# A change to a kernel

A Trainium2 kernel in Tile. Each change is traced through the code before it is run; then its result is given, and at the end why.

## The inputs

From the reference program:

~~~python
D_MODEL = 1024
BATCH = 1
SEQ = 512
DEPTH = 2
GRID_W = 64
CTX_LEN = 256
EPS = 1e-6
HEAD_DIM = 64
D_MIX = D_MODEL
W_GROUP = D_MIX // 4
SSD_HEADS = W_GROUP // HEAD_DIM
SSD_GROUPS = 2
SSD_STATE = 64
SSD_CONV = 5
SSD_CHUNK = 128
SSD_XBC = W_GROUP + 2 * SSD_GROUPS * SSD_STATE
COLS_A = W_GROUP + SSD_XBC + 2 * SSD_HEADS
HY_CH = W_GROUP
HY_ORDER = 2
HY_SHORT = 3
HY_EMB = 33
HY_BANDS = (HY_EMB - 1) // 2
HY_FILT = 64
HY_TARGET = 1e-2
HY_FAST_PCT = 0.3
HY_SLOW_PCT = 1.5
HY_MAX_DECAY = math.log(HY_TARGET) / HY_FAST_PCT
HY_MIN_DECAY = math.log(HY_TARGET) / HY_SLOW_PCT
COLS_B = (HY_ORDER + 1) * HY_CH
ATT_HEADS = W_GROUP // HEAD_DIM
ATT_KV = 2
COLS_ATT = ATT_HEADS * HEAD_DIM + 2 * ATT_KV * HEAD_DIM
WINDOW = 128
BLOCK = 128
ROPE_THETA = 10000.0
OFF_B = COLS_A
OFF_C = OFF_B + COLS_B
OFF_D = OFF_C + COLS_ATT
D_IN = OFF_D + COLS_ATT
D_FF = 4 * D_MODEL
kernel_name = 'hybrid_parallel_groups_flow_block'
~~~

The reference program's inputs, by name, type and shape:

~~~text
x: float32 [1, 512, 1024]
c: float32 [1, 1024]
ctx: float32 [1, 256, 1024]
c_ctx: float32 [1024]
w_mod: float32 [2, 1024, 6144]
b_mod: float32 [2, 6144]
norm_mix_pre: float32 [2, 1024]
norm_mix_post: float32 [2, 1024]
norm_mlp_pre: float32 [2, 1024]
norm_mlp_post: float32 [2, 1024]
w_in: float32 [2, 1024, 2568]
w_out: float32 [2, 1024, 1024]
ssd_conv_w: float32 [2, 5, 512]
ssd_conv_b: float32 [2, 512]
ssd_a_log: float32 [2, 2, 4]
ssd_dt_bias: float32 [2, 2, 4]
ssd_d: float32 [2, 4]
ssd_norm: float32 [2, 256]
hy_conv_w: float32 [2, 3, 768]
hy_conv_b: float32 [2, 768]
hy_w1: float32 [2, 33, 64]
hy_b1: float32 [2, 64]
hy_freq1: float32 [2, 64]
hy_w2: float32 [2, 64, 64]
hy_b2: float32 [2, 64]
hy_freq2: float32 [2, 64]
hy_w3: float32 [2, 64, 1024]
hy_b3: float32 [2, 1024]
hy_bias: float32 [2, 2, 256]
attn_sink: float32 [2, 4]
q_norm: float32 [2, 64]
k_norm: float32 [2, 64]
mlp_w1: float32 [2, 1024, 4096]
mlp_w2: float32 [2, 4096, 1024]
~~~

## The kernel

This version passes the check below. Parts that the changes do not touch are left out, as marked.

~~~python
import math
from contextlib import ExitStack
import numpy as np
import concourse.bass as bass
import concourse.tile as tile
from concourse import mybir
from concourse.masks import make_identity
from concourse._compat import with_exitstack
F32 = mybir.dt.float32
F32R = mybir.dt.float32r
BF16 = mybir.dt.bfloat16
I32 = mybir.dt.int32
AF = mybir.ActivationFunctionType
ALU = mybir.AluOpType
AX = mybir.AxisListType
ADD, SUB, MUL = ALU.add, ALU.subtract, ALU.mult
D = 1024
SEQ = 512
CTX = 256
NTOK = SEQ + CTX
NT = NTOK // 128
DEPTH = 2
HD = 64
EPS = 1e-6
D_FF = 4096
GRID_W = 64
ROPE_THETA = 10000.0
HY_EMB = 33
HY_BANDS = 16
HY_TARGET = 1e-2
HY_MAX_DECAY = math.log(HY_TARGET) / 0.3
HY_MIN_DECAY = math.log(HY_TARGET) / 1.5
OFF_B, OFF_C, OFF_D = 776, 1544, 2056
WU = 264
NEG = -1.0e30
P_CW, P_CB, P_HW, P_HB, P_HBIAS = 0, 20, 24, 42, 48
P_NMIX, P_NMLP, P_BM, P_SN, P_B3 = 52, 60, 68, 100, 102
P_N = 110
R_DTB, R_AL, R_DS, R_SK, R_QN, R_KN, R_N = 0, 8, 16, 20, 24, 88, 152
def hi12(v):
    v = np.ascontiguousarray(v, np.float32)
    u = v.view(np.uint32)
    u = (u + np.uint32(0x7FF) + ((u >> np.uint32(12)) & np.uint32(1))) & np.uint32(0xFFFFF000)
    return u.view(np.float32)
def hilo(v):
    h = hi12(np.asarray(v, np.float64).astype(np.float32))
    lo = hi12((np.asarray(v, np.float64) - h).astype(np.float32))
    return h, lo
def shape_constants():
    out = {}
    for n in (SEQ, CTX):
# ... lines 52 to 56 left out
        F = np.stack([np.cos(th) + sg * np.sin(th), np.cos(th) - sg * np.sin(th)])
# ... lines 58 to 81 left out
    zs, dec = [], []
    deltas = np.abs(np.linspace(HY_MIN_DECAY, HY_MAX_DECAY, 256).astype(f32))
    for n in (SEQ, CTX):
        pos = np.arange(n, dtype=f32)
        t = np.linspace(0.0, 1.0, n).astype(f32)
# ... lines 87 to 93 left out
    col = np.tile(np.arange(GRID_W, dtype=f32), SEQ // GRID_W)
# ... lines 95 to 102 left out
    out["tri"] = tri.reshape(128, 640)
    wm = np.zeros((128, 3, 128), f32)
    wm[:, 0] = np.where(i[None, :] >= i[:, None], 0, NEG)
    wm[:, 2] = np.where(i[None, :] <= i[:, None], 0, NEG)
    out["wmask"] = wm.reshape(128, 384)
    return {k_: np.ascontiguousarray(v, np.float32) for k_, v in out.items()}
def layout(inp):
    f = {k: np.ascontiguousarray(v) for k, v in inp.items()}
    L = DEPTH
    a = {k: f[k] for k in ("w_mod", "b_mod", "norm_mix_post", "norm_mlp_post", "w_in", "w_out",
                           "mlp_w1", "mlp_w2", "hy_w2")}
    a["x"] = f["x"][0]
    a["ctx"] = f["ctx"][0]
    a["cT"] = np.ascontiguousarray(
        np.stack([f["c"][0], f["c_ctx"]]).reshape(2, 8, 128).transpose(2, 1, 0).reshape(128, 16))
    a["hw1"] = f["hy_w1"].transpose(1, 0, 2).reshape(HY_EMB, 128)
    a["hw3"] = f["hy_w3"].reshape(128, 1024)
    pp = np.zeros((L, 128, P_N), np.float32)
    def cols(v, n):
        return v.reshape(L, n, 128).transpose(0, 2, 1)
    pp[:, :, P_CW:P_CW + 20] = f["ssd_conv_w"].reshape(L, 5, 4, 128).transpose(0, 3, 2, 1).reshape(L, 128, 20)
    pp[:, :, P_CB:P_CB + 4] = cols(f["ssd_conv_b"], 4)
    pp[:, :, P_HW:P_HW + 18] = f["hy_conv_w"].reshape(L, 3, 6, 128).transpose(0, 3, 2, 1).reshape(L, 128, 18)
    pp[:, :, P_HB:P_HB + 6] = cols(f["hy_conv_b"], 6)
    pp[:, :, P_HBIAS:P_HBIAS + 4] = f["hy_bias"].reshape(L, 4, 128).transpose(0, 2, 1)
    pp[:, :, P_NMIX:P_NMIX + 8] = cols(f["norm_mix_pre"], 8)
    pp[:, :, P_NMLP:P_NMLP + 8] = cols(f["norm_mlp_pre"], 8)
    bm = f["b_mod"].reshape(L, 6, 8, 128)[:, [0, 1, 3, 4]]
    pp[:, :, P_BM:P_BM + 32] = bm.transpose(0, 3, 1, 2).reshape(L, 128, 32)
    pp[:, :, P_SN:P_SN + 2] = cols(f["ssd_norm"], 2)
    pp[:, :, P_B3:P_B3 + 8] = cols(f["hy_b3"], 8)
    a["pf"] = np.stack([f[nm].reshape(128) for nm in ("hy_b1", "hy_b2", "hy_freq1", "hy_freq2")], axis=1)
    a["pp"] = pp
    a["rows"] = np.concatenate([f["ssd_dt_bias"].reshape(L, 8), f["ssd_a_log"].reshape(L, 8), f["ssd_d"],
                                f["attn_sink"], f["q_norm"], f["k_norm"]], axis=1)
    a.update(shape_constants())
    return {k: np.ascontiguousarray(v) for k, v in a.items()}
MARKS = None
PRIO_W = 4000
PM = (3, 2, 1)
PSC = 0
QM = 0
SF = (5, 6, 8, 8)
SQA = 0
LOE = 0
W0 = (1, 2)
EN = (("dve",), ("act", "dve"), ("dve",))
W2 = (1, 1, 2, 1)
W_IN_UNITS = (("dq", [(2056, 256)]), ("dkv", [(2312, 256)]), ("cq", [(1544, 256)]), ("ckv", [(1800, 256)]),
              ("h0", [(776, 256)]), ("h1", [(1032, 256)]), ("h2", [(1288, 256)]),
              ("z", [(0, 256), (768, 8)]), ("x0", [(256, 256)]), ("x1", [(512, 256)]))
def chain(*gens):
    for g in gens:
        yield from g
def cut(x, c0, n):
    return x[0][:, c0:c0 + n] if c0 < SEQ else x[1][:, c0 - SEQ:c0 - SEQ + n]
class K:
    def __init__(self, tc, A, out, taps, ctx, nlayers=DEPTH):
        self.tc, self.nc, self.A, self.out, self.taps = tc, tc.nc, A, out, taps
        self.nl = nlayers
        P = lambda n, b, **kw: ctx.enter_context(tc.tile_pool(name=n, bufs=b, **kw))
        self.cst = P("cst", 1)
        self.lp = P("lp", 1)
        self.raw_p = P("raw", 3)
        self.wsp_p = P("wsp", 4)
        self.t2_p = P("t2", 5)
        self.sm_p = P("sm", 3)
        self.n = 0
        self.st = ""
        self.lab = "setup"
        self.slots = {}
    def weave(self, *gens):
        live = [[g, n, self.st, self.lab] for g, n in gens]
        while live:
            for e in list(live):
                self.st = e[2]
                self.mark(e[3])
                for _ in range(e[1]):
                    if next(e[0], self) is self:
                        live.remove(e)
                        break
                e[2], e[3] = self.st, self.lab
    def do(self, *gens):
        for g in gens:
            for _ in g:
                pass
    def mark(self, label):
        self.lab = label
        if MARKS is not None:
            MARKS.append((label, int(self.nc.get_next_instruction_name().split("-")[-1])))
    def nm(self, s):
        self.n += 1
        return f"{s}_{self.n}"
    def push(self, name, tags, side="left", psum=False):
        kw = dict(space=bass.MemoryType.PSUM) if psum else dict(side=side)
        pool = self.tc.alloc_tile_pool(name=self.nm(name), bufs=1, reuse_waits="tile", **kw)
        for tag, v in tags.items():
            assert tag not in self.slots, tag
            self.slots[tag] = (pool,) + v
        return pool, list(tags)
    def pop(self, h):
        h[0].release()
        for t in h[1]:
            del self.slots[t]
    def a(self, tag, shape=None, dt=None):
        pool, w, d, b = self.slots[tag]
        shape = [128] + list((shape,) if isinstance(shape, int) else shape or (w,))
        assert int(np.prod(shape[1:])) <= w, (tag, shape)
        return pool.tile(shape, dt or d, tag=tag, name=self.nm(tag), bufs=b)
    def t2(self, shape=(128, 512), dt=F32):
        return self.t2_p.tile(list(shape), dt, tag="t", name=self.nm("t"))
    def sm(self, n, dt=F32, tag="s", bufs=None):
        if n > 8:
            bufs = {"s": 4, "ry": 2}.get(tag, 1)
        return self.sm_p.tile([128, n], dt, tag=f"{self.st}{tag}{n}", name=self.nm("s"), bufs=bufs)
    def pg(self):
        return self.a("pg")
    def hi(self, dst, src, eng="act"):
        if eng == "act":
            self.nc.scalar.activation(dst, src, AF.Copy)
        else:
            self.nc.vector.tensor_copy(dst, src)
    def lo(self, dst, src, h):
        self.nc.vector.tensor_tensor(dst, src, h.bitcast(F32), SUB)
    def rsqrt(self, ms, n):
# ... lines 228 to 243 left out
    def rms_r(self, ss, n, width):
        ms = self.sm(n, F32, "ms", 4)
        self.nc.vector.tensor_scalar(ms, ss, 1.0 / width, EPS, MUL, ADD)
        return self.rsqrt(ms, n)
    def mm3(self, out, ah, al, bh, bl, first, last):
        mm = self.nc.tensor.matmul
        mm(out, ah, bh, start=first, stop=False)
        mm(out, ah, bl, start=False, stop=False)
        mm(out, al, bh, start=False, stop=last)
    def tap(self, name, ap, where=None):
        if name in self.taps:
            o = self.taps[name]
            self.nc.sync.dma_start(o if where is None else o[where], ap)
    def plan(self):
        A, U = self.A, []
        for l in range(self.nl):
            w = A["w_in"][l]
            for nm, pcs in W_IN_UNITS:
# ... lines 262 to 272 left out
        self.units = U
        self.upos = {k: i for i, (k, _) in enumerate(U)}
        self.utiles = {}
        self.unext = 0
    def mlp_order(self):
        o = [("a", 0, 0), ("a", 0, 1)]
        for f in range(1, 8):
            o += [("a", f, 0), ("b", f - 1, 0), ("b", f - 1, 1), ("a", f, 1)]
        return o + [("b", 7, 0), ("b", 7, 1)]
    def load_units(self, upto, prio=PRIO_W):
        nc = self.nc
        with self.tc.high_priority(offset=prio):
            while self.unext <= min(upto, len(self.units) - 1):
                key, halves = self.units[self.unext]
                hs = []
                for pcs in halves:
                    nk = pcs[0].shape[0] // 128
                    wd = WU if nk == 4 else 512
                    raw = self.raw_p.tile([128, nk, wd], F32, tag="r", name=self.nm("r"))
                    if key[1] == "o" and key[2] < 2:
                        sp = self.a("wx", (2, nk, wd))
                    else:
                        sp = self.wsp_p.tile([128, 2, nk, wd], F32R, tag="w", name=self.nm("w"))
                    n = 0
                    for ap in pcs:
                        w = ap.shape[1]
                        nc.sync.dma_start(raw[:, :, n:n + w], ap.rearrange("(k p) n -> p k n", p=128))
                        n += w
                    self.hi(sp[:, 0, :, :n], raw[:, :, :n])
                    self.lo(sp[:, 1, :, :n], raw[:, :, :n], sp[:, 0, :, :n])
                    hs.append(sp)
                self.utiles[key] = hs
                self.unext += 1
    def unit(self, *key, ahead=1):
        self.load_units(self.upos[key] + ahead)
        hs = self.utiles[key]
        def w(part, k, c0, n):
            return hs[k // 4][:, part, k % 4, c0:c0 + n]
        return w
    def tform(self, w, c0, XT, block):
        p = self.pg()
        mm = self.nc.tensor.matmul
        b0, bn = block
        for k in range(8):
            Xh, Xl = cut(XT[0][k], b0, bn), cut(XT[1][k], b0, bn)
            self.mm3(p[:, :bn], w(0, k, c0, 128), w(1, k, c0, 128), Xh, Xl, k == 0, k == 7)
        return p
    def nform(self, w, c0, n, XT, t, out):
        for k in range(8):
            xh, xl = cut(XT[0][k], 128 * t, 128), cut(XT[1][k], 128 * t, 128)
            self.mm3(out, xh, xl, w(0, k, c0, n), w(1, k, c0, n), k == 0, k == 7)
    def nform2(self, ws, X, t, out):
        ts = slice(128 * t, 128 * t + 128)
        for k in range(4):
            w = ws[k // 2][:, :, k % 2]
            self.mm3(out, X[k][0][:, ts], X[k][1][:, ts], w[:, 0], w[:, 1], k == 0, k == 3)
    def setup(self):
        nc, A = self.nc, self.A
        self.ident = self.cst.tile([128, 128], F32, name="ident")
        make_identity(nc, self.ident)
        self.identr = self.cst.tile([128, 128], F32R, name="identr")
        nc.vector.tensor_copy(self.identr, self.ident)
        self.cT = self.cst.tile([128, 8, 2], F32, name="cT")
        nc.sync.dma_start(self.cT.rearrange("p k c -> p (k c)"), A["cT"])
        th = self.sm(16)
        nc.scalar.activation(th, self.cT.rearrange("p k c -> p (k c)"), AF.Tanh, scale=0.5)
        ch = self.sm(16)
        nc.vector.tensor_scalar(ch, self.cT.rearrange("p k c -> p (k c)"), 0.5, None, MUL)
        self.scT = self.cst.tile([128, 8, 2], F32, name="scT")
        nc.vector.scalar_tensor_tensor(self.scT.rearrange("p k c -> p (k c)"), th, 1.0, ch, ADD, MUL)
        self.jn = self.cst.tile([128, 1024], BF16, name="jn")
        self.pp = []
        for l in range(self.nl):
            t = self.cst.tile([128, P_N], F32, name=f"pp{l}")
            nc.sync.dma_start(t, A["pp"][l])
            self.pp.append(t)
        self.tri = self.cst.tile([128, 5, 128], F32, name="tri")
        self.rope = self.cst.tile([128, 2, 4, 64], F32, name="rope")
        self.wmask = self.cst.tile([128, 384], F32R, name="wmask")
        self.rows = self.cst.tile([128, DEPTH, R_N], F32, name="rows")
        self.xd = self.tc.dram_tile([NTOK, D], F32, name="xd")
        self.us_d = [self.tc.dram_tile([6, 128, NTOK], F32, name=f"us{l}") for l in range(self.nl)]
        self.xb_d = [self.tc.dram_tile([4, 128, NTOK], F32, name=f"xb{l}") for l in range(self.nl)]
        self.sz_d = [self.tc.dram_tile([NTOK, 256], F32, name=f"sz{l}") for l in range(self.nl)]
        self.y_d = [self.tc.dram_tile([4, 128, NTOK], F32, name=f"yy{l}") for l in range(self.nl)]
        self.spec = {(l, n): self.tc.dram_tile([n // 128, 128, 1024], F32, name=f"spec{l}_{n}")
                     for l in range(self.nl) for n in ((SEQ, CTX) if l < DEPTH - 1 else (SEQ,))}
        self.mods = {}
        self.gates = {}
    def setup2(self):
        nc, A = self.nc, self.A
        nc.sync.dma_start(self.tri.rearrange("p a b -> p (a b)"), A["tri"])
        nc.sync.dma_start(self.rope.rearrange("p a b c -> p (a b c)"), A["rope"])
        nc.gpsimd.dma_start(self.wmask, A["wmask"])
        for l in range(self.nl):
            nc.sync.dma_start(self.rows[:, l, :], A["rows"][l:l + 1].to_broadcast([128, R_N]))
    def mod_section(self, l, s):
# ... lines 370 to 373 left out
        for k in range(8):
            raw = self.a("wm") if "wm" in self.slots else self.raw_p.tile([128, 1024], F32, tag="r", name=self.nm("r"))
# ... lines 376 to 388 left out
    def mod_cols(self, l, s, idx, gain=None):
# ... lines 390 to 395 left out
        o = self.lp.tile([128, 8, 2], F32, tag=f"mod{idx}", name=self.nm("mod"), bufs=2)
# ... lines 397 to 417 left out
    def gate(self, l, s, which):
        t = self.a("gt")
        self.nc.sync.dma_start(t, self.gates[l, s][which:which + 1].to_broadcast([128, 1024]))
        return t
    def pre_norm(self, xs, xrs):
        nc = self.nc
        self.st = "r"
        ss = self.sm(len(xs))
        for i, x in enumerate(xs):
            nc.scalar.activation(self.jn if xrs[i] is x else xrs[i], x, AF.Square, accum_out=ss[:, i:i + 1])
        r = self.rms_r(ss, len(xs), D)
        for i, x in enumerate(xs):
            nc.scalar.activation(xrs[i], x, AF.Copy, scale=r[:, i:i + 1])
    def new_xt(self, halves=(0, 1), need=True):
        return [[(self.a(f"xl{h}"), self.a(f"xc{h}") if need else None) for h in halves for _ in range(4)] for _ in range(2)]
    def push_xt(self, halves=(0, 1), need=True):
        tags = {}
        for h in halves:
            tags[f"xl{h}"] = (SEQ, F32R, 8)
            if need:
                tags[f"xc{h}"] = (CTX, F32R, 8)
        return self.push("xt", tags)
    def pre_pair(self, xr2, pair, XT, a, sh, eng):
        nc = self.nc
        w = 0 if pair < 2 else 1
        c0 = 256 * pair
        for kp in range(4):
            p = self.a("pn") if "pn" in self.slots else self.pg()
            for j in range(2):
                for i in range(2):
                    k = 2 * kp + j
                    nc.tensor.transpose(p[:, 256 * j + 128 * i:256 * j + 128 * i + 128],
                                        xr2[i][:, 128 * k:128 * k + 128], self.ident)
            for j in range(2):
                k = 2 * kp + j
                f = self.a("tn") if "tn" in self.slots else self.t2((128, 256))
                nc.scalar.activation(f, p[:, 256 * j:256 * j + 256], AF.Identity,
                                     scale=a[:, k, w:w + 1], bias=sh[:, k, w:w + 1])
                xh = cut(XT[0][k], c0, 256)
                self.hi(xh, f, eng[k % len(eng)])
                self.lo(cut(XT[1][k], c0, 256), f, xh)
# ... lines 459 to 475 left out
    def filter_head(self):
# ... lines 477 to 482 left out
        for i in range(2):
            dst = self.a("fh")
            for n, o in seqs:
# ... lines 486 to 488 left out
                MAGIC = 12582912.0
# ... lines 490 to 494 left out
        self.h2 = src
    def filter_tables(self, n):
        big = n == SEQ
        ts = []
        for i in range(4 if big else 1):
            t = self.a("ft")
            self.nc.gpsimd.dma_start(t, self.A["ker%d" % n][i])
            ts.append(t.rearrange("p (a b k) -> p a b k", a=2, b=2) if big else
                      t.rearrange("p (a b c k) -> p a b c k", a=2, b=2, c=2))
        return ts
    def filter_seq(self, l, n, tabs, v=""):
# ... lines 506 to 514 left out
        for o in range(2):
# ... lines 516 to 539 left out
            for cs in range(2):
                X = [self.a("fx" + v, (nb, 256)) for _ in range(2)]
# ... lines 542 to 555 left out
                for kc in range(h // 128):
# ... lines 557 to 574 left out
                    yield
    def conv(self, acc, ps, n, w, b, taps):
        nc = self.nc
        r = taps // 2
        u = self.t2()
        nc.scalar.activation(u[:, :n], ps[:, :n], AF.Copy)
        nc.scalar.activation(acc[:, :n], ps[:, :n], AF.Identity, scale=w[:, r:r + 1], bias=b)
        for j in range(taps):
            s = j - r
            if s == 0:
                continue
            t0, t1 = max(0, -s), n - max(0, s)
            nc.vector.scalar_tensor_tensor(acc[:, t0:t1], u[:, t0 + s:t1 + s], w[:, j:j + 1], acc[:, t0:t1], MUL, ADD)
    def hyena_in(self, l, XT):
        self.mark("hyena_in")
        lat, cx = (0, SEQ), (SEQ, CTX)
# ... lines 591 to 601 left out
    def hyena(self, l, n, off, YT):
# ... lines 603 to 609 left out
        def tmp(shape):
            return self.a("hf", shape) if big else self.t2((128,) + shape)
        def bank(tag):
            return self.a(tag if big else "pc")
# ... lines 614 to 616 left out
        for o in range(2):
            ft = {}
            def ftab(sg, tcx, hl, kc):
                i = kc if big else 0
                if i not in ft:
                    ft[i] = self.a("ht")
                    nc.gpsimd.dma_start(ft[i], A["fwd%d" % n][i])
                if big:
                    c0 = 512 * sg + 256 * tcx + 128 * hl
                else:
                    c0 = 512 * sg + 256 * hl + 128 * kc
                return ft[i][:, c0:c0 + 128]
# ... lines 629 to 635 left out
            X = []
# ... lines 637 to 647 left out
            def xs(sg, tcx, hl):
                c0 = 256 * (tcx if big else sg)
                return X[sg if big else 0][:, hl, c0:c0 + 256]
# ... lines 651 to 710 left out
    def ssd_in(self, l, XT):
# ... lines 712 to 715 left out
        lat, cx = (0, SEQ), (SEQ, CTX)
        pp = self.pp[l]
        w = self.unit(l, "z")
        dtr = self.lp.tile([128, NT, 8], F32, tag="dtr", name=self.nm("dtr"))
# ... lines 720 to 748 left out
    def ssd_pre(self, l, dtr):
# ... lines 750 to 754 left out
        L = lambda tag, shape: self.lp.tile(shape, F32, tag=tag, name=self.nm(tag))
# ... lines 756 to 760 left out
        nc.scalar.activation(e, e, AF.Exp, scale=-1.0)
# ... lines 762 to 779 left out
        E = L("sE", [128, 5, NT, 8])
# ... lines 781 to 792 left out
    def ssd(self, l, YT):
# ... lines 794 to 829 left out
        before = {}
# ... lines 831 to 841 left out
        for seq in (((0, 4),) if not need else ((0, 4), (4, 2))):
            t0, cnt = seq
            ss = self.lp.tile([128, 4], F32, tag="sss", name=self.nm("sss"))
            sz = {}
            for t in range(t0, t0 + cnt):
                xv = xt[t // 2][:, t % 2, 0:256]
                tk = slice(128 * t, 128 * t + 128)
                p = self.a("ps")
                nc.tensor.matmul(p[:, 0:256].rearrange("p (g i) -> p g i", g=2), bt[:, tk], ct[:, :, tk], start=True, stop=True)
                sc = self.a("sf", (2, 2, 128))
                for d in range(2):
# ... lines 853 to 855 left out
                for d in range(2):
                    for h in range(4):
                        nc.scalar.activation(xdt[:, d, h], xv[:, 64 * h:64 * h + 64], AF.Copy, scale=dt[:, t, 4 * d + h:4 * d + h + 1])
                Ms = []
                for d in range(2):
                    md = self.a("sf", (4, 128))
                    for h in range(4):
                        nc.scalar.activation(md[:, h], self.tri[:, d], AF.Copy, scale=da[:, t, 4 * d + h:4 * d + h + 1])
                    p = self.a("psd")
                    nc.tensor.matmul(p, self.strict(d), md.rearrange("p h i -> p (h i)"),
                                     start=True, stop=True)
                    nc.scalar.activation(md.rearrange("p h i -> p (h i)"), p, AF.Exp)
                    m = md.rearrange("p (g h) i -> p g h i", g=2)
                    nc.vector.tensor_tensor(m, m, sc[:, d].unsqueeze(2).to_broadcast([128, 2, 2, 128]), MUL)
                    Ms.append(m)
                py = self.a("psd")
                for hh in range(4):
                    for d in range(2):
                        nc.tensor.matmul(py[:, 64 * hh:64 * hh + 64], Ms[d][:, hh // 2, hh % 2, :], xdt[:, d, hh, :],
                                         start=d == 0, stop=d == 1)
                y = self.a("sy", (256))
                for h in range(4):
                    nc.scalar.activation(y[:, 64 * h:64 * h + 64], xv[:, 64 * h:64 * h + 64], AF.Copy, scale=rows[:, R_DS + h:R_DS + h + 1])
                nc.vector.tensor_tensor(y, py[:, 0:256], y, ADD)
                dirs = [d for d in range(2) if t != first[d]]
                po = self.a("ps")
                for d in dirs:
                    for gi in range(2):
                        c0 = 256 * d + 128 * gi
                        nc.tensor.matmul(po[:, c0:c0 + 128], ct[:, gi, tk], before[d, t], start=True, stop=True)
                yo = self.a("sf", (2, 256))
                ds = slice(4 * dirs[0], 4 * dirs[-1] + 4)
                hd = lambda a: a.rearrange("p (h d) -> p h d", d=64)[:, ds]
                nc.vector.tensor_tensor(hd(yo.rearrange("p d c -> p (d c)")), hd(po),
                                        eo[:, t, ds].unsqueeze(2).to_broadcast([128, 4 * len(dirs), 64]), MUL)
                for d in dirs:
# ... lines 892 to 894 left out
                nc.vector.scalar_tensor_tensor(sz[t], y, 0.5, sz[t], MUL, MUL)
                nc.scalar.activation(py[:, 0:256], sz[t], AF.Square, accum_out=ss[:, t - t0:t - t0 + 1])
                yield
            r = self.rms_r(ss[:, 0:cnt], cnt, 256)
            for t in range(t0, t0 + cnt):
                nc.vector.tensor_scalar(sz[t], sz[t], r[:, t - t0:t - t0 + 1], None, MUL)
            for c in range(2):
                p = self.a("psd")
                n = 128 * cnt
                for t in range(t0, t0 + cnt):
                    nc.tensor.transpose(p[:, 128 * (t - t0):128 * (t - t0) + 128], sz[t][:, 128 * c:128 * c + 128], self.ident)
                yn = self.a("sf")
                nc.vector.tensor_scalar(yn[:, :n], p[:, :n], self.pp[l][:, P_SN + c:P_SN + c + 1], None, MUL)
                yh = cut(YT[0][c], 128 * t0, n)
                self.hi(yh, yn[:, :n])
                self.lo(cut(YT[1][c], 128 * t0, n), yn[:, :n], yh)
                yield
    def strict(self, d):
        return self.tri[:, 3, :] if d == 0 else self.tri[:, 2, :]
    def qkv_in(self, l, br, XT, pre=()):
        self.mark("qkv_in")
        nc = self.nc
        need = l < DEPTH - 1
        qk = [self.a("qk", (2, 384)) for _ in range(3)]
        V = [self.a("V", (NT, 128)) for _ in range(2)]
        w = {}
        def part(nm, ts):
            if nm not in w:
                w[nm] = self.unit(l, br + nm, ahead=0 if pre else 1)
            for t in ts:
                if nm == "q" and not (t < 4 or need):
                    continue
                p = self.pg()
                self.nform(w[nm], 0, 256, XT, t, p[:, :256])
                if nm == "q":
                    nc.scalar.activation(qk[t // 2][:, t % 2, 0:256], p[:, 0:256], AF.Copy)
                    continue
                nc.scalar.activation(qk[t // 2][:, t % 2, 256:384], p[:, 0:128], AF.Copy)
                for kv in range(2):
                    pv = p[:, 128 + 64 * kv:192 + 64 * kv]
                    self.hi(V[kv][:, t, 0:64], pv)
                    self.lo(V[kv][:, t, 64:128], pv, V[kv][:, t, 0:64])
        for i, f in enumerate(pre):
            f()
            for nm in ("q", "kv"):
                part(nm, (2 * i, 2 * i + 1))
        if not pre:
            for nm in ("q", "kv"):
                part(nm, range(NT))
        return qk, V
    def qk_prep(self, l, br, qk):
# ... lines 946 to 951 left out
        if br == "d":
            ss = self.lp.tile([128, NT, 6], F32, tag="dss", name=self.nm("dss"))
            for t in range(NT):
# ... lines 955 to 957 left out
                if SQA:
                    for h in range(h0, 6):
                        nc.scalar.activation(sq[:, 64 * h:64 * h + 64], qk[t // 2][:, t % 2, 64 * h:64 * h + 64], AF.Square,
                                             accum_out=ss[:, t, h:h + 1])
                    continue
                nc.scalar.activation(sq[:, 64 * h0:384], src, AF.Square)
                nc.vector.tensor_reduce(ss[:, t, h0:6], sq[:, 64 * h0:384].rearrange("p (h d) -> p h d", d=64), AX.X, ADD)
            r = self.lp.tile([128, NT, 6], F32, tag="drr", name=self.nm("drr"))
            if need:
# ... lines 967 to 993 left out
    def qk_split(self, l, kv, qk):
# ... lines 995 to 997 left out
        QS = [self.a("QK") for _ in range(2)]
        KS = [self.a("QK") for _ in range(2)]
        for pair in range(3):
            SQ, SK = [], []
            for t in (2 * pair, 2 * pair + 1):
                src = qk[t // 2][:, t % 2]
                if t < 4 or need:
                    sq = self.a("sqk", (2, 2, 64))
                    q_ = src[:, 128 * kv:128 * kv + 128].rearrange("p (h d) -> p h d", d=64)
                    self.hi(sq[:, :, 0], q_)
                    self.lo(sq[:, :, 1], q_, sq[:, :, 0])
                    SQ.append(sq)
                sk = self.a("sqk", (2, 2, 64))
                kk = src[:, 256 + 64 * kv:320 + 64 * kv].unsqueeze(1).to_broadcast([128, 2, 64])
                self.hi(sk[:, 0], kk)
                self.lo(sk[:, 1], kk, sk[:, 0])
                SK.append(sk)
            cs = slice(256 * pair, 256 * pair + 256)
            jobs = []
            if SQ:
                jobs += [([q[:, hh] for q in SQ], QS[hh]) for hh in range(2)]
            jobs += [([k_[:, hl] for k_ in SK], KS[hl]) for hl in range(2)]
            for j in range(0, len(jobs), 2):
                p = self.a("pm")
                for jj in range(2):
                    for i in range(2):
                        nc.tensor.transpose(p[:, 256 * jj + 128 * i:256 * jj + 128 * i + 128],
                                            jobs[j + jj][0][i].bitcast(F32).rearrange("p a d -> p (a d)"), self.ident)
                nc.scalar.activation(jobs[j][1][:, cs], p[:, 0:256], AF.Copy)
                nc.vector.tensor_copy(jobs[j + 1][1][:, cs], p[:, 256:512])
        return QS, KS
    def attention(self, l, br, qk, V):
        ops = [self.qk_split(l, kv, qk) for kv in range(2)]
        for kv, (QS, KS) in enumerate(ops):
            self.attend(l, br, kv, QS, KS, V[kv], False)
            if l < DEPTH - 1:
                self.attend(l, br, kv, QS, KS, V[kv], True)
    def attend(self, l, br, kv, QS, KS, V, ctx_part):
        self.mark("attend")
        nc = self.nc
        self.st = "a"
        rows = self.rows[:, l, :]
        win = br == "c"
        qts = (4, 5) if ctx_part else (0, 1, 2, 3)
        nq = 128 * len(qts)
        q0 = 128 * qts[0]
        yt = self.a("yt")
        for hh in range(2):
            h = 2 * kv + hh
            po = self.a("po")
            for pr in range(len(qts) // 2):
                pair = qts[2 * pr:2 * pr + 2]
                Ps = {}
                for t in pair:
                    ps = self.a("ps")
                    qs = QS[hh][:, 128 * t:128 * t + 128]
                    if ctx_part:
                        segs = [(512, 512, 256)]
                    elif win:
                        b0, b1 = max(t - 1, 0), min(t + 1, 3)
                        nl = 128 * (b1 - b0 + 1)
                        segs = [(512 - nl, 128 * b0, nl), (512, 512, 256)]
                    else:
                        segs = [(0, 0, 512), (512, 512, 256)]
                    lo = segs[0][0]
                    for o, k0, kn in segs:
                        loc = win and o < 512
                        nc.tensor.matmul(ps[:, o:o + kn], qs, KS[0][:, k0:k0 + kn], start=True, stop=False)
                        nc.tensor.matmul(ps[:, o:o + kn], qs, KS[1][:, k0:k0 + kn], start=False, stop=not loc)
                        if loc:
                            m0 = 128 if t == 0 else 0
                            nc.tensor.matmul(ps[:, o:o + kn], self.identr, self.wmask[:, m0:m0 + kn], start=False, stop=True)
                    n = 768 - lo
                    mx, nm_, sm_ = self.sm(1), self.sm(1), self.sm(1)
                    nc.vector.tensor_reduce(mx, ps[:, lo:768], AX.X, ALU.max)
                    if win:
                        nc.vector.tensor_scalar(nm_, mx, 0.125, rows[:, R_SK + h:R_SK + h + 1], MUL, ALU.max)
                        nc.vector.tensor_scalar(nm_, nm_, -1.0, None, MUL)
                    else:
                        nc.vector.tensor_scalar(nm_, mx, -0.125, None, MUL)
                    P = self.a("P")
                    nc.scalar.activation(P[:, :n], ps[:, lo:768], AF.Exp, bias=nm_, scale=0.125, accum_out=sm_)
                    if win:
                        es = self.sm(1)
                        nc.scalar.activation(es, rows[:, R_SK + h:R_SK + h + 1], AF.Exp, bias=nm_)
                        nc.vector.tensor_tensor(sm_, sm_, es, ADD)
                    nc.vector.reciprocal(sm_, sm_)
                    if (t + hh) % 3 < PSC:
                        nc.scalar.activation(P[:, :n], P[:, :n], AF.Copy, scale=sm_)
                    else:
                        nc.vector.tensor_scalar(P[:, :n], P[:, :n], sm_, None, MUL)
                    Ps[t] = (P, lo, segs)
                kts = [(c, list(pair)) for c in (4, 5)]
                if not ctx_part:
                    kts += [(c, [t for t in pair if not win or abs(t - c) <= 1]) for c in range(4)]
                kts = [x for x in kts if x[1]]
                for i in range(0, len(kts), 2):
                    p = self.a("pm")
                    pt = self.a("pt", (2, 512))
                    n, cols = 0, []
                    for c, ts in kts[i:i + 2]:
                        cols.append(n)
                        for t in ts:
                            P, lo, segs = Ps[t]
                            o, k0, kn = segs[-1] if c >= 4 else segs[0]
                            col = o - lo + 128 * c - k0
                            nc.tensor.transpose(p[:, n:n + 128], P[:, col:col + 128], self.ident)
                            n += 128
                    self.hi(pt[:, 0, :n], p[:, :n])
                    self.lo(pt[:, 1, :n], p[:, :n], pt[:, 0, :n])
                    for j, (c, ts) in enumerate(kts[i:i + 2]):
                        m = 128 * len(ts)
                        qo = 128 * ts[0] - q0
                        for hl in range(2):
                            nc.tensor.matmul(po[:, qo:qo + m], V[:, c, :], pt[:, hl, cols[j]:cols[j] + m],
                                             start=i + j == 0 and hl == 0, stop=i + j == len(kts) - 1 and hl == 1)
            up = self.a("tA")
            nc.scalar.activation(up[64:128, :nq], po[64:128, :nq], AF.Copy)
            nc.vector.tensor_tensor(yt[64 * hh:64 * hh + 64, :nq], po[0:64, :nq], up[64:128, :nq], ADD)
        nc.gpsimd.dma_start(self.y_d[l][(0 if win else 2) + kv][:, q0:q0 + nq], yt[:, :nq])
    def gated_norm(self, src, dst, gate):
        nc = self.nc
        self.st = "n"
        ss = self.sm(len(src))
        for i, y in enumerate(src):
            nc.scalar.activation(self.jn if dst[i] is y else dst[i], y, AF.Square, accum_out=ss[:, i:i + 1])
        r = self.rms_r(ss, len(src), D)
        for i, y in enumerate(src):
            nc.vector.scalar_tensor_tensor(dst[i], y, r[:, i:i + 1], gate, MUL, MUL)
    def residual(self, ts, ys, xsrc, last):
        nc = self.nc
        xs = []
        for t, y in zip(ts, ys):
            x = self.a("x")
            nc.sync.dma_start(x, xsrc(t))
            nc.vector.tensor_tensor(x, x, y, ADD)
            nc.gpsimd.dma_start((self.out if last else self.xd)[128 * t:128 * t + 128], x)
            xs.append(x)
        if not last:
            self.pre_norm(xs, ys)
    def x_in(self, l, t):
        if l == 0:
            return self.A["x"][128 * t:128 * t + 128] if t < 4 else self.A["ctx"][128 * t - 512:128 * t - 384]
        return self.xd[128 * t:128 * t + 128]
    QKV_TAGS = {"qk": (768, F32, 5), "V": (768, F32R, 4)}
    def run(self):
        nc = self.nc
        self.plan()
        self.setup()
        pf = self.push("fil", {"fh": (768, F32, 2), "fw": (256, F32, 1),
                               "kd": (512, F32, 4), "ko": (512, F32, 2),
                               "fk": (512, F32, 1), "fw3": (1024, F32, 1), "dec": (512, F32, 2),
                               "ft": (1024, F32R, 4), "fx": (1024, F32R, 3)}, "right")
        pp = self.push("pp", {"pf1": (512, F32, 2), "pf2": (512, F32, 2), "pf3": (512, F32, 1),
                              "pmod": (512, F32, 1), "pg": (512, F32, 2)}, psum=True)
        fl = self.push("filL", {"kd0": (512, F32, 8), "ko0": (512, F32, 4), "fk0": (512, F32, 2), "fx0": (1024, F32R, 4), "wm": (1024, F32, 6)})
        self.filter_loads()
        tb = self.filter_tables(SEQ)
        self.filter_head()
        def pre(pair):
            self.mark("pre")
            x2 = self.wsp_p.tile([128, 2, 4 * WU], F32, tag="w", name=self.nm("w"))
            xr2 = [x2[:, i, 0:1024] for i in range(2)]
            for i in range(2):
                nc.sync.dma_start(xr2[i], self.x_in(0, 2 * pair + i))
            self.pre_norm(xr2, xr2)
            return xr2
        xr = [pre(0)]
        self.weave((chain(self.mod_cols(0, 0, 0), self.mod_cols(0, 1, 1, P_NMIX)), W0[0]),
                   (self.filter_seq(0, SEQ, tb, "0"), W0[1]))
        self.pop(fl)
        XTp = self.push_xt()
        fa = self.push("qkv", self.QKV_TAGS)
        XT = self.new_xt()
        xr += [pre(1), pre(2)]
        for pair in range(3):
            self.mark("pre")
            self.pre_pair(xr[pair], pair, XT, self.mods[0, 1], self.mods[0, 0], EN[0])
        self.load_units(1, 0)
        if self.nl > 1:
            self.do(self.filter_seq(1, SEQ, tb))
        self.do(self.filter_seq(0, CTX, self.filter_tables(CTX)))
        self.setup2()
        self.qkv = self.qkv_in(0, "d", XT)
        self.pop(pp)
        self.pop(pf)
        for l in range(self.nl):
            XT, XTp, fa = self.layer(l, XT, XTp, fa)
    def layer(self, l, XT, XTp, fa):
        nc = self.nc
        need = l < DEPTH - 1
        nt = NT if need else 4
        n = 128 * nt
        more = l + 1 < self.nl
        ra = self.push("attR", {"P": (768, F32, 4), "tA": (512, F32, 1), "tP": (384, F32, 2), "yt": (512, F32, 1),
                                "QK": (768, F32R, 8), "pt": (1024, F32R, 2), "sqk": (256, F32R, 4)}, "right")
        pp = self.push("ppA", {"ps": (1024, F32, PM[2]), "po": (512, F32, 1), "pm": (512, F32, PM[0]), "pg": (512, F32, PM[1])}, psum=True)
        for br in "dc":
            if br == "c":
                self.qkv = self.qkv_in(l, br, XT)
            qk, V = self.qkv
            self.qk_prep(l, br, qk)
            self.attention(l, br, qk, V)
        self.hyena_in(l, XT)
        self.ssd_in(l, XT)
        self.pop(ra)
        self.pop(fa)
        self.pop(XTp)
        self.pop(pp)
        yp = self.push_xt((0,), need)
        sd = self.push("ssd", {"sb": (768, F32, 1), "sc": (2 * n, F32, 1), "sx": (768, F32, 3), "st": (768, F32, 2),
                               "sf": (512, F32, SF[0] if need else SF[2]), "sy": (256, F32, 3 if need else 6), "sz": (256, F32, 4)}, "right")
        hyt = {"hz": (512, F32, 2), "hf": (512, F32, SF[1] if need else SF[3]), "ht": (1024, F32R, 3 if need else 6), "hx": (1024, F32R, 2),
               "hu": (1024, F32R, 4)}
        if need:
            hyt.update({"hzc": (256, F32, 2), "hxc": (1024, F32R, 1), "huc": (1024, F32R, 2)})
        hy = self.push("hy", hyt, "right")
        pp = self.push("ppB", {"ps": (512, F32, 1), "psd": (512, F32, 2), "ph2": (512, F32, 1 if need else 2),
                               "ph3": (512, F32, 2), "pc": (512, F32, 1), "pg": (512, F32, 1)}, psum=True)
        YT = self.new_xt((0,), need)
        self.load_units(self.upos[l, "o", 3])
        hys = [(self.hyena(l, SEQ, 0, YT), W2[0])]
        mods = [self.mod_gate(l, 2, "norm_mix_post"), self.mod_cols(l, 3, 2), self.mod_cols(l, 4, 3, P_NMLP),
                self.mod_gate(l, 5, "norm_mlp_post")]
        if need:
            hys.append((self.hyena(l, CTX, SEQ, YT), W2[3]))
        if l + 1 < self.nl:
            mods += [self.mod_cols(l + 1, 0, 0), self.mod_cols(l + 1, 1, 1, P_NMIX)]
        self.weave(*hys, (self.ssd(l, YT), W2[1]), (chain(*mods), W2[2]))
        self.pop(pp)
        self.pop(hy)
        self.pop(sd)
        yb = self.push_xt((1,), need)
        fin = self.push("fin", {"ya": (1024, F32, nt), "x": (1024, F32, 2), "gt": (1024, F32, 2 if need else 1),
                                "tn": (256, F32, 2)}, "right")
        wx = self.push("wx", {"wx": (2048, F32R, 4)}, "right")
        pn = self.push("ppN", {"pn": (512, F32, 2)}, psum=True)
        pp = self.push("ppC", {"py": (1024, F32, 3)}, psum=True)
        self.mark("ysplit")
        yb4 = self.new_xt((1,), need)
        YT = [YT[i] + yb4[i] for i in range(2)]
        for c in range(4):
            for o, nn in ((0, SEQ), (SEQ, CTX)) if need else ((0, SEQ),):
                y_ = self.t2()[:, :nn]
                nc.sync.dma_start(y_, self.y_d[l][c][:, o:o + nn])
                yh = cut(YT[0][4 + c], o, nn)
                self.hi(yh, y_, "dve")
                self.lo(cut(YT[1][4 + c], o, nn), y_, yh)
        for i in range(2):
            for c in range(8):
                for o, nn in ((0, SEQ), (SEQ, CTX)) if need else ((0, SEQ),):
                    self.tap(f"yt{l}_{i}", cut(YT[i][c], o, nn).bitcast(F32), (slice(128 * c, 128 * c + 128), slice(o, o + nn)))
        ys = [self.a("ya") for _ in range(nt)]
        def place(lc, pairs):
            new = [[self.a(f"x{lc}{h}") for h in range(2) for _ in range(4)] for _ in range(2)]
            for i in range(2):
                XT2[i][:] = [(x, None) for x in new[i]] if lc == "l" else [(x[0], y) for x, y in zip(XT2[i], new[i])]
            return [lambda t=t: self.pre_pair(ys[t:t + 2], t // 2, XT2, self.mods[l, 3], self.mods[l, 2], EN[1]) for t in pairs]
        XT2, todo = [[], []], []
        for t in range(0, nt, 2):
            self.w_out(l, YT, ys, t)
            self.residual((t, t + 1), ys[t:t + 2], lambda i: self.x_in(l, i), False)
            if t == 2:
                todo = place("l", (0, 2))
# ... lines 1262 to 1269 left out
        self.pop(wx)
        hp = self.push("H", {"H": (n, F32R, 12)}, "right")
        pp = self.push("ppM", {"pg": (512, F32, 6)}, psum=True)
        r = self.mlp(l, XT2, (yb, yp), nt, more, todo[0])
        self.pop(hp)
        self.pop(fin)
        if more:
            fa = self.push("qkv", self.QKV_TAGS)
            self.qkv = self.qkv_in(l + 1, "d", r[0], r[2])
        self.pop(pp)
        self.pop(pn)
        return r[0], r[1], fa
    def w_out(self, l, YT, ys, t0):
# ... lines 1283 to 1289 left out
        py = []
        for t in (t0, t0 + 1):
            p = self.a("py")
            for q in range(2):
                for kp in order:
                    for k in range(2):
                        w = self.utiles[l, "o", kp][q][:, :, k]
                        yh, yl = (cut(YT[i][2 * kp + k], 128 * t, 128) for i in range(2))
                        self.mm3(p[:, 512 * q:512 * q + 512], yh, yl, w[:, 0], w[:, 1],
                                 kp == order[0] and k == 0, kp == order[-1] and k == 1)
            py.append(p)
            self.tap(f"y{l}", p, slice(128 * t, 128 * t + 128))
        self.gated_norm(py, ys[t0:t0 + 2], self.gt)
    def mlp(self, l, XT, XTp, nt, more, rest):
        nc = self.nc
        blocks = [(0, 512), (512, 256)] if nt == NT else [(0, 512)]
        H = {}
        def heads(f, ws):
            hs = [(w, c, self.a("H"), self.a("H")) for w in ws for c in range(2)]
            H.setdefault(f, []).extend(x[2:] for x in hs)
            return hs
        def up(hs, blocks):
            self.mark("mlp1")
            for o, nn in blocks:
                for w, c, hh, hl in hs:
                    p = self.tform(w, 128 * c, XT, (o, nn))
                    r = self.t2()[:, :nn]
                    nc.scalar.activation(r, p[:, :nn], AF.Relu)
                    nc.scalar.activation(hh[:, o:o + nn], r, AF.Square)
                    nc.vector.tensor_tensor(r, r, r, MUL)
                    self.lo(hl[:, o:o + nn], r, hh[:, o:o + nn])
        hs = heads(0, [self.unit(l, "a", 0, q, ahead=0) for q in range(2)])
        b0 = blocks if nt == NT else [(0, 256), (256, 256)]
        up(hs, b0[:1])
        rest()
        up(hs, b0[1:])
        ya = [self.a("ya") for _ in range(nt)]
        for ab, f, q in self.mlp_order()[2:-2]:
# ... lines 1328 to 1330 left out
            else:
                self.mark("mlp2")
                for t in range(nt):
                    p = self.pg()
                    self.nform2(self.utiles[l, ab, f, q], H[f], t, p)
                    dst = ya[t][:, 512 * q:512 * q + 512]
# ... lines 1337 to 1349 left out
        for t0 in range(0, nt, 2):
            if t0 in (0, 4):
                gt = self.gate(l, 5, t0 // 4)
            for q in range(2):
                for t in (t0, t0 + 1):
                    p = self.pg()
                    self.nform2(self.utiles[l, "b", 7, q], H[7], t, p)
                    dst = ya[t][:, 512 * q:512 * q + 512]
                    nc.vector.tensor_tensor(dst, p, dst, ADD)
            y2 = ya[t0:t0 + 2]
            self.gated_norm(y2, y2, gt)
            self.residual((t0, t0 + 1), y2, lambda i: self.xd[128 * i:128 * i + 128], not more)
            if more:
                pre.append(lambda y2=y2, t0=t0: self.pre_pair(y2, t0 // 2, XTn, self.mods[l + 1, 1], self.mods[l + 1, 0], EN[2]))
        return XTn, XTp, pre
@with_exitstack
def build(ctx, tc, A, out, taps=None, nlayers=DEPTH):
    K(tc, A, out, taps or {}, ctx, nlayers).run()
def kernel(**inputs):
    import concourse.bacc as bacc
    from concourse.bass_utils import run_bass_kernel_spmd
    a = layout({k: np.asarray(v) for k, v in inputs.items()})
    nc = bacc.Bacc("TRN2", target_bir_lowering=False, num_devices=1)
    A = {k: nc.dram_tensor(f"in_{k}_dram", v.shape, mybir.dt.from_np(v.dtype), kind="ExternalInput").ap()
         for k, v in a.items()}
    out = nc.dram_tensor("out_0_dram", (SEQ, D), F32, kind="ExternalOutput").ap()
    with tile.TileContext(nc) as tc:
        build(tc, A, out)
    r = run_bass_kernel_spmd(nc, [{f"in_{k}_dram": v for k, v in a.items()}], core_ids=[0])
    return r.results[0]["out_0_dram"].reshape(1, SEQ, D)
~~~

## The check

Each version is built for the chip and then run in the instruction-level simulator with its race detector on. The run must end, and the outputs must be finite and agree with the reference within bounds. A version can fail by a data race, a semaphore race, a deadlock, NaN or inf, wrong values, a read of memory that it has not written, or a refusal by the build. The simulator fills memory that was never written with NaN and refuses most reads of bytes that still belong to an earlier tile. Tile gives a tile its slot at its first write; tiles of one tag take their slots in the order in which the code first writes them, while other ready work may be reordered; a deadlock over slots is found when the kernel is built.

## Change 1, to the kernel above

~~~diff
--- before.py
+++ after.py
@@ -146,6 +146,7 @@
 SQA = 0
 LOE = 0
 W0 = (1, 2)
+QF = 0
 EN = (("dve",), ("act", "dve"), ("dve",))
 W2 = (1, 1, 2, 1)
 W_IN_UNITS = (("dq", [(2056, 256)]), ("dkv", [(2312, 256)]), ("cq", [(1544, 256)]), ("ckv", [(1800, 256)]),
@@ -1174,11 +1175,19 @@
             self.mark("pre")
             self.pre_pair(xr[pair], pair, XT, self.mods[0, 1], self.mods[0, 0], EN[0])
         self.load_units(1, 0)
+        self.setup2()
+        if QF == 0:
+            self.qkv = self.qkv_in(0, "d", XT)
+        if QF < 2:
+            self.do(self.filter_seq(0, CTX, self.filter_tables(CTX)))
+        if QF == 1:
+            self.qkv = self.qkv_in(0, "d", XT)
         if self.nl > 1:
             self.do(self.filter_seq(1, SEQ, tb))
-        self.do(self.filter_seq(0, CTX, self.filter_tables(CTX)))
-        self.setup2()
-        self.qkv = self.qkv_in(0, "d", XT)
+        if QF > 1:
+            self.do(self.filter_seq(0, CTX, self.filter_tables(CTX)))
+        if QF == 2:
+            self.qkv = self.qkv_in(0, "d", XT)
         self.pop(pp)
         self.pop(pf)
         for l in range(self.nl):
~~~

### Trace

1. The diff, in order.
   - Hunk 1 adds a module constant, `QF = 0`. It touches no buffer.
   - Hunk 2 is in `run`, after `self.load_units(1, 0)`. `self.setup2()` moves up to the front. It touches `tri`, `rope`, `wmask` and `rows` of pool `cst`.
   - `self.qkv_in(0, "d", XT)` moves ahead of both filter runs. It touches PSUM tag `pg`, tags `qk` and `V`, the weight units, and pools `raw` and `wsp`.
   - `filter_seq(0, CTX, self.filter_tables(CTX))` moves ahead of `filter_seq(1, SEQ, tb)`. It touches tags `ft`, `fx` and the other filter tags, and DRAM `spec[0, 256]`.
   - The branches for `QF == 1`, `QF > 1` and `QF == 2` are dead at `QF = 0`.

2. The constant and the branches. With `QF = 0`, `if QF == 0` runs `qkv_in`, and `if QF < 2` runs the CTX filter. `QF == 1` is skipped, `self.nl > 1` holds (`DEPTH` is 2) so the layer-1 filter runs, and the last two branches are skipped. The executed order is setup2, qkv_in, CTX tables and filter, layer-1 SEQ filter, pops. Each call still happens exactly once, so none is lost or doubled.

3. `setup2`. The tiles `self.tri`, `self.rope`, `self.wmask` and `self.rows` are created in `setup`, each in a pool of one buffer and each with its own name. The printed readers of them are in the layers (`attend`, `ssd`, `strict`, the `rows` reads), all after `setup2` in either order. `nc.gpsimd.dma_start(self.wmask, A["wmask"])` writes F32R from an F32 source, and the Trainium skill says of DMA that a float32r destination always casts and that a cast belongs to the GpSimd queue. That is the queue used, and the line is unchanged. Closed.

4. `qkv_in` early. Do its inputs exist? `XT` is filled by three `pre_pair` calls that come before it. `pg` is in the pushed `pp` pool with 2 buffers, and `qk` and `V` are in `fa`, pushed with `QKV_TAGS`. Three `qk` tiles fit 5 slots and two `V` tiles fit 4.
   - The weight units: `load_units(1, 0)` has loaded units 0 and 1 (`dq`, `dkv`), each of two halves, so 4 `w` tiles in the 4 slots of `wsp`, after the `xr` tiles of `pre` have been used up by `pre_pair`.
   - `unit(l, "dkv")` with `ahead=1` asks for unit 2, whose halves wait for the two `dq` tiles. These are read by the q part for `t` in 0..5, all coded earlier, so they get released.
   - None of the printed readers depends on a filter result. Closed: the early call waits on nothing that comes later.

5. The `ft` tag. Who holds its slots? The push gives `"ft": (1024, F32R, 4)`, so 4 slots. `tb = self.filter_tables(SEQ)` runs `for i in range(4 if big else 1)` with `big` true: four tiles, each written by `self.nc.gpsimd.dma_start(t, self.A["ker%d" % n][i])`. All 4 slots are taken by `tb[0..3]`.
   - `filter_seq(0, SEQ, tb, "0")` is the first reader, in the first weave.
   - Next in the changed code comes `self.filter_tables(CTX)`: `big` is false, so one trip and one tile. It is the fifth first write of tag `ft`, so its DMA needs a slot from one of `tb[0..3]`.
   - Then `filter_seq(1, SEQ, tb)` takes the same `tb` as its tables, coded after that fifth write. The release of a tile depends on all of its accessors, so the `tb` slots are not free until the layer-1 reads have run.

6. Question: can the layer-1 reads run ahead of the CTX filter, so that the fifth `ft` tile gets its slot after all? Other ready work may be reordered, so program order alone does not settle it. The tags shared by the two calls decide.
   - Both calls have `v=""`. Each runs `X = [self.a("fx" + v, (nb, 256)) for _ in range(2)]` inside `for o in range(2)` and `for cs in range(2)`.
   - So each uses tag `fx`, which has 3 slots, and asks for 2 × 2 × 2 = 8 tiles. CTX takes tiles 1 to 8 and layer 1 takes 9 to 16, with first writes in that order.
   - First trip of CTX (`o=0`, `cs=0`): X tiles 1 and 2 take two slots. Second trip (`cs=1`): tile 3 takes the third slot, and tile 4 needs a release among 1 to 3.
   - Tiles 1 to 3 are operands of the transform in `for kc in range(h // 128)`, whose body is left out. Its only tables in this call are `tabs`, the fifth `ft` tile.
   - Until that DMA has written the tile, those reads cannot run, tiles 1 to 3 keep their slots, and tile 4 is never first written.
   - Layer 1's tile 9 stands behind tiles 4 to 8 in the tag order. So layer 1 cannot form its X operands and cannot do its transform with `tb`.

7. The ring, closed. The fifth `ft` write waits for a release of `tb`. That release waits for the layer-1 transform reading `tb`. That transform waits for `fx` tiles 9 and on. Those wait for CTX `fx` tiles to be released. Those wait for the CTX transform. That waits for the fifth `ft` write. No instruction outside the ring frees a slot in either tag.
   - The left-out body of `filter_seq` (lines 557 to 574) is not printed. The finding needs only that it uses its `tabs` argument with its X tiles, which is what the call passes them for.

8. Does the old order avoid this? There `filter_seq(1, SEQ, tb)` came first, with `fx` tiles 1 to 8 and the `tb` reads all coded before the fifth `ft` write. Each wait then pointed at earlier code. The change reverses exactly this pair.

9. Could it show as stale data instead? The slot goes to the new tile only after the release, so the CTX table does not overwrite `tb` while layer 1 still needs it. The scheduler finds no slot rather than a wrong one. Finite wrong values and NaN do not arise first.

10. The remaining places. `self.spec[l, n]` has separate tiles for (0, 256) and (1, 512), so swapping the calls makes no clash there. `pg`, `qk` and `V` were closed in step 4. No shape, pool size or operand changes, so no space sum moves.

11. Weighing. The early `setup2` and `qkv_in` are sound. The single fault is the fifth tile of a 4-slot tag, written before the last reader of the four tiles it must displace, with `fx` order blocking that reader. It holds on any schedule that keeps tag order. The forecast is a slot deadlock found when the kernel is built.

Verdict before the run: it deadlocks (chance of passing: 4 in 100).

### Result

The version deadlocked.

~~~text
DeadlockException: Deadlock detected!
Tile ft_254_1290 (needed by I-1291, InstDMACopy from kernel.py::502) is waiting for a slot of tag 'ft' of pool 'fil_3' (bufs=4); all of that tag's slots are held by ft_10_132, ft_11_134, ft_12_136, ft_13_138.
Tile fx_281_1370 (needed by I-1377, InstTensorTensor from kernel.py::227) is waiting for a slot of tag 'fx' of pool 'fil_3' (bufs=3); all of that tag's slots are held by fx_271_1339, fx_272_1340, fx_280_1369.
Tile dec_364_1674 (needed by I-1675, InstDMACopy from kernel.py::523) is waiting for a slot of tag 'dec' of pool 'fil_3' (bufs=2); all of that tag's slots are held by dec_324_1507, dec_329_1519.
Tile ko_316_1478 (needed by I-1479, InstTensorScalarPtr from kernel.py::546) is waiting for a slot of tag 'ko' of pool 'fil_3' (bufs=2); all of that tag's slots are held by ko_307_1448, ko_309_1455.
Tile pf2_308_1450 (needed by I-1451, InstMatmult from kernel.py::552) is waiting for a slot of tag 'pf2' of pool 'pp_4' (bufs=2); all of that tag's slots are held by pf2_283_1373, pf2_285_1380.
Tile kd_326_1511 (needed by I-1512, InstTensorScalarPtr from kernel.py::529) is waiting for a slot of tag 'kd' of pool 'fil_3' (bufs=4); all of that tag's slots are held by kd_292_1404, kd_294_1409, kd_297_1416, kd_299_1421.
Tile w_678_2953 (needed by I-2955, InstActivation from kernel.py::223) is waiting for a slot of tag 'w' of pool 'wsp' (bufs=4); all of that tag's slots are held by w_245_1101, w_247_1106, w_668_2787, w_670_2792.
Tile pf1_330_1521 (needed by I-1522, InstMatmult from kernel.py::527) is waiting for a slot of tag 'pf1' of pool 'pp_4' (bufs=2); all of that tag's slots are held by pf1_325_1509, pf1_327_1514.
Tile r_957_4095 (needed by I-4097, InstDMACopy from kernel.py::300) is waiting for a slot of tag 'r' of pool 'raw' (bufs=3); all of that tag's slots are held by r_677_2952, r_679_2957, r_955_4090.
If the tiles on a line above must be live at the same time, raise bufs= for their tag or give some of them another tag.
[cut]
~~~

## Trying a fix

Steps 5 to 7 found it: `ft_254_1290` is the CTX table, held off by `tb`, the four tiles `ft_10_132` to `ft_13_138`. The line `fx_281_1370` is the blocked `fx` of step 6. The repair must end `tb` with layer 0; loading the SEQ tables again keeps the new order without more space.

~~~diff
--- before.py
+++ after.py
@@ -1184,5 +1184,5 @@
             self.qkv = self.qkv_in(0, "d", XT)
         if self.nl > 1:
-            self.do(self.filter_seq(1, SEQ, tb))
+            self.do(self.filter_seq(1, SEQ, self.filter_tables(SEQ)))
         if QF > 1:
             self.do(self.filter_seq(0, CTX, self.filter_tables(CTX)))
~~~

The last reader of `tb` is now the layer-0 filter, coded before the CTX table, so that table gets a slot. Of the four new SEQ tables three take the other `tb` slots and the fourth waits for the CTX filter, again earlier code. `ft` stays at 4 slots and no space total grows. The new risk is four more casting DMAs on the GpSimd queue, or a fault in left-out lines that the ring hid; both look small. Chance of passing: 88 in 100.

The patched version passed the check.

The run confirms that ending `tb` with layer 0 clears the deadlock; the patched version was not run on a chip. The patch cures the fault and keeps the new order, giving up the reuse of `tb`: the SEQ tables are loaded twice. "The repair must end `tb` with layer 0" is too strong, since step 8's order also avoids the ring. The same line serves the dead branch `QF == 1`, which no run tested.

## Why change 1 failed

The deciding rule is in the check: a tile gets its slot at its first write, and tiles of one tag do so in code order. A slot frees only after its tile's readers. Before the change the same calls ran with the same slot counts. The order alone protected them: every reader of `tb` was coded before the CTX table's first write.

On a chip. The build stops while the instructions are being ordered, so no program exists and nothing reaches a chip.

The trace in hindsight. The forecast was right, by the real cause. Steps 5 to 7 decided it, and they hold.

That the transform reads `tabs` together with its X tiles rested on left-out lines, as step 7 said; the stall fits it, and so does the pass of the patched version. The failing run settles step 6's open question: reordering did not let the layer-1 reads through.

To carry over. When a change moves a call that allocates a tile of a full tag, check that at least one of the tiles holding that tag has all its readers coded before the new tile's first write; each new tile needs one such slot. If there is none, check whether the late readers of one holder can still run before the new tile is written: a dependence on the new tile's data, or a second shared tag such as `fx` here, can prevent it.
